# A change to a kernel

A Trainium2 kernel in Tile. Each change is traced through the code before it is run; then its result is given, and at the end why.

## The inputs

From the reference program:

~~~python
D_MODEL = 1024
BATCH = 1
SEQ = 512
DEPTH = 2
DEC_BATCH = 8
DEC_SEQ = 16
PAST_LEN = 256
CHUNK = 64
N_PREV_CHUNKS = 8
WINDOW = N_PREV_CHUNKS * CHUNK
BAND = (N_PREV_CHUNKS + 1) * CHUNK
N_HEADS = 8
HEAD_DIM = 64
ATTN_W = N_HEADS * HEAD_DIM
CONV_W = 512
CONV_K = 3
REL_CLIP = 128
N_REL = 2 * REL_CLIP + 1
D_FF = 2816
EPS = 1e-6
NEG_INF = -1e30
IN_COLS = 3 * CONV_W + 3 * ATTN_W + 2 * D_MODEL
kernel_name = "hybrid_shortconv_chunkband_macaron_step"
_drawn_inputs = setup_inputs
def setup_inputs(seed: int = 0) -> dict:
    key = jax.random.key(seed)
    ks = jax.random.split(key, 24)
    f32 = jnp.float32
    kv_rows = min(WINDOW, PAST_LEN)
    def nrm(k, shape, scale):
        return jax.random.normal(k, shape, f32) * scale
    def gain(k, shape):
        return 1.0 + 0.02 * jax.random.normal(k, shape, f32)
    return {
        "x_prompt": nrm(ks[0], (BATCH, SEQ, D_MODEL), 1.0),
        "x_sample": nrm(ks[1], (DEC_BATCH, DEC_SEQ, D_MODEL), 1.0),
        "cache_k": nrm(ks[2], (DEPTH, DEC_BATCH, kv_rows, N_HEADS, HEAD_DIM), 1.0),
        "cache_v": nrm(ks[3], (DEPTH, DEC_BATCH, kv_rows, N_HEADS, HEAD_DIM), 1.0),
        "state_conv": nrm(ks[4], (DEPTH, DEC_BATCH, CONV_K - 1, CONV_W), 1.0),
        "norm_ffn1": gain(ks[5], (DEPTH, D_MODEL)),
        "w_ffn1_gu": nrm(ks[6], (DEPTH, D_MODEL, 2 * D_FF), D_MODEL ** -0.5),
        "w_ffn1_down": nrm(ks[7], (DEPTH, D_FF, D_MODEL), D_FF ** -0.5),
        "norm_mix": gain(ks[8], (DEPTH, D_MODEL)),
        "w_in": nrm(ks[9], (DEPTH, D_MODEL, IN_COLS), D_MODEL ** -0.5),
        "b_gate": nrm(ks[10], (DEPTH, 2 * D_MODEL), 0.02),
        "w_conv": nrm(ks[11], (DEPTH, CONV_K, CONV_W), CONV_K ** -0.5),
        "rel_bias": nrm(ks[12], (DEPTH, N_HEADS, N_REL), 0.1),
        "w_conv_out": nrm(ks[13], (DEPTH, CONV_W, D_MODEL), CONV_W ** -0.5),
        "w_attn_out": nrm(ks[14], (DEPTH, ATTN_W, D_MODEL), ATTN_W ** -0.5),
        "w_o": nrm(ks[15], (DEPTH, D_MODEL, D_MODEL), D_MODEL ** -0.5),
        "norm_ffn2": gain(ks[16], (DEPTH, D_MODEL)),
        "w_ffn2_gu": nrm(ks[17], (DEPTH, D_MODEL, 2 * D_FF), D_MODEL ** -0.5),
        "w_ffn2_down": nrm(ks[18], (DEPTH, D_FF, D_MODEL), D_FF ** -0.5),
        "norm_final": gain(ks[19], (D_MODEL,)),
    }
def setup_inputs(seed=0):
    import zlib
    import numpy as np
    out = dict(_drawn_inputs(seed))
    spreads = {}
    factors = {'norm_ffn1': 3.304,
     'b_gate': 29.241,
     'rel_bias': 20.466,
     'norm_ffn2': 5.412,
     'norm_final': 8.049}
    for name, (base, spread) in spreads.items():
        noise = np.random.default_rng([zlib.crc32(name.encode()), seed]).standard_normal(out[name].shape)
        drawn = base * np.exp(spread * noise) if base else spread * noise
        out[name] = __import__('jax').numpy.asarray(drawn.astype(out[name].dtype))
    for name, factor in factors.items():
        out[name] = (out[name] * factor).astype(out[name].dtype)
    return out
~~~

## The kernel

This version passes the check below. Parts that the changes do not touch are left out, as marked.

~~~python
from contextlib import ExitStack
import numpy as np
import concourse.bass as bass
import concourse.tile as tile
from concourse import mybir
from concourse._compat import with_exitstack
from concourse.masks import make_identity
F32 = mybir.dt.float32
F32R = mybir.dt.float32r
AF = mybir.ActivationFunctionType
ALU = mybir.AluOpType
PSUM = bass.MemoryType.PSUM
P = 128
# ... lines 14 to 17 left out
NB = 8
TS = 16
T = SEQ + NB * TS
HT = T // 2
# ... lines 22 to 27 left out
KT = D // P
FT = FF // P
FH = FT // 2
CT = CW // P
# ... lines 32 to 37 left out
NP = KT // 2
# ... lines 39 to 42 left out
GROUPS = (T - FEAT) // P
# ... lines 44 to 51 left out
XT4, XN6, XT7, X21, X22, X11, XT5 = range(7)
# ... lines 53 to 59 left out
    at = 0
# ... lines 61 to 65 left out
    at, n = chunk_at(name, j)
    return n == 4 and at + n < FT
def ffn_order(name):
    chunks, plain = FFNS[name]
    out, held, j0 = [], [], 0
    for n in chunks:
        ms = list(range(KT)) if held else []
        step = max(2, -(-KT // n))
        for j in range(j0, j0 + n):
            out.append(("std" if j < plain else "gu", j))
            if ms and by_seven(name, held[0]):
                for _ in range((ROWS if n > 2 else (1, 1)).count(j - j0)):
                    out.append(("rows", (ms[:4], held)))
                    ms = ms[4:]
            elif ms:
                out.append(("down", [(m, held) for m in ms[:step]]))
                ms = ms[step:]
        held = list(range(j0, j0 + n))
# ... lines 84 to 87 left out
def mixer_order():
    mix = lambda *rows: ("mix", rows)
# ... lines 90 to 99 left out
def stages():
    out, done = [], []
    def end(kind):
# ... lines 103 to 107 left out
        held = 0
# ... lines 109 to 130 left out
        held = 0
        for what, _ in mixer_order():
# ... lines 133 to 143 left out
def two(ps):
    return ps[:, :, :HT]
def halves(t):
    return t.rearrange("p (a b) -> p a b", a=2)
@with_exitstack
def trunk(ctx: ExitStack, tc: tile.TileContext, xin, wst, small, pbias, samplebias, kcache, vcache, gfin,
          yout, yrows, ko, vo, co):
    nc = tc.nc
    PE, DVE, ACT, POOL, SP = nc.tensor, nc.vector, nc.scalar, nc.gpsimd, nc.sync
    cp = ctx.enter_context(tc.tile_pool(name="cp", bufs=1))
    xp = ctx.enter_context(tc.tile_pool(name="xp", bufs=1))
    hp = ctx.enter_context(tc.tile_pool(name="hp", bufs=KT))
    wp = ctx.enter_context(tc.tile_pool(name="wp", bufs=3))
    tp = ctx.enter_context(tc.tile_pool(name="tp", bufs=4))
    sp = ctx.enter_context(tc.tile_pool(name="sp", bufs=2))
    ps = ExitStack()
    banks = {}
    def layout(name, pairs):
        ps.close()
        banks.clear()
        for tag, n in (("acc", 2 * pairs), ("pr", 4 - 4 * pairs), ("att", 4)):
            if n:
                banks[tag] = ps.enter_context(
                    tc.tile_pool(name=f"{tag}{name}", bufs=n, space=PSUM, reuse_waits="tile"))
    ORDERED = {mybir.EngineType.PE, mybir.EngineType.DVE, mybir.EngineType.Activation}
    def acc(name):
        return banks["acc"].tile([P, 2, 512], F32, tag="acc", name=name)
# ... lines 171 to 175 left out
        return tp.tile([P, UW], F32, tag="t", name=name)[:, :T]
    def split(hi, lo, src):
        ACT.copy(hi, src)
        DVE.tensor_tensor(out=lo, in0=src, in1=hi.bitcast(F32), op=ALU.subtract)
# ... lines 180 to 188 left out
    inner, at = set(), 0
# ... lines 190 to 199 left out
    lent, lean, at = {}, set(), 0
    for name, (_, units) in zip([f"{k}{l}" for l in range(L) for k in "amb"], stages()):
# ... lines 202 to 220 left out
                raw = pool[0].tile([P, CH], F32, tag="raw", name=f"raw{n}", bufs=1)
            else:
                raw = wp.tile([P, CH], F32, tag="raw", name=f"raw{n}", bufs=3)
# ... lines 224 to 226 left out
    def add(out, a, b, op=ALU.add):
        DVE.tensor_tensor(out=out, in0=a, in1=b, op=op)
# ... lines 229 to 281 left out
        hi = wp.tile([P, CH], F32R, tag="whi", name=f"whi{i}", bufs=3)
        lo = wp.tile([P, CH], F32R, tag="wlo", name=f"wlo{i}", bufs=3)
# ... lines 284 to 290 left out
    def flush():
        for lo, src, hi in pending:
            DVE.tensor_tensor(out=lo, in0=src, in1=hi.bitcast(F32), op=ALU.subtract)
        pending.clear()
    used = [0]
    def slab(hold=False):
# ... lines 297 to 315 left out
    hold = [False]
    class Tiles:
# ... lines 318 to 320 left out
        def take(self):
            if self.at == self.n:
                self.cur, (kind, _, width) = slab(hold[0])
                assert kind == "plain"
                self.at, self.n = 0, width // P
            j = self.at
            self.at += 1
            return tuple(c[:, j * P : (j + 1) * P] for c in self.cur)
    tiles = Tiles()
# ... lines 330 to 332 left out
        ACT.activation(two(ps), halves(x[m]), AF.Copy, scale=scale)
    def multiply(ps, ws, xs, first, last, seeded=False):
        (wh, wl), (xh, xl) = ws, xs
        for j, (w, x) in enumerate(((wh, xh), (wh, xl), (wl, xh))):
            for a in range(2):
                PE.matmul(ps[:, a, :HT], w, x[a] if isinstance(x, tuple) else x[:, a * HT : (a + 1) * HT],
                          start=first and j == 0 and not seeded, stop=last and j == 2,
                          skip_group_check=seeded)
    def steps(ps, ops, at=(), seeded=False):
# ... lines 342 to 347 left out
    def product(ps, ops, at=(), seeded=False):
        for _ in steps(ps, ops, at, seeded):
            pass
# ... lines 351 to 376 left out
            raws.append(wp.tile([P, CH], F32, tag="raw", name="raw0", bufs=3))
# ... lines 378 to 406 left out
    class Stats:
# ... lines 408 to 432 left out
        def rows(ps, turned):
            for i in range(2):
                q = slice(i * HP, (i + 1) * HP)
                PE.matmul(ps[i], ones[q].to_broadcast([HP, P]), turned[q, : ps[i].shape[1]], start=True, stop=True)
# ... lines 437 to 443 left out
        DVE.tensor_tensor(out=halves(out), in0=two(ps), in1=halves(rr), op=ALU.mult)
    class Expand(Stats):
# ... lines 446 to 453 left out
        def final(self, m, square=True, late=False):
# ... lines 455 to 465 left out
            end = m == KT - 1
# ... lines 467 to 469 left out
            B = E[:, 0:3:2] if not odd else halves(tmp(f"xb{n}")) if late else O[:, 3:5]
# ... lines 471 to 483 left out
            else:
# ... lines 485 to 494 left out
                def rest():
                    ACT.copy(hi[:, 0:3], O[:, 0:3])
                    self.late.append((lo[:, 0:3], O[:, 0:3], hi[:, 0:3]))
                    if end:
                        self.flush()
# ... lines 500 to 506 left out
        def plain(self, m):
# ... lines 508 to 510 left out
            def low(lo, src, hi):
                DVE.scalar_tensor_tensor(out=lo, in0=src, scalar=g, in1=hi.bitcast(F32),
                                         op0=ALU.mult, op1=ALU.subtract)
# ... lines 514 to 518 left out
            hi, lo = (self.fp.tile([P, 7, HT], F32R, name=f"x{i}{n}", tag=f"x{i}{kp}") for i in ("hi", "lo"))
            self.ops.append((hi, lo))
            if kp % 2 == 0:
                self.side = [hp.tile([P, T], F32R, tag=f"h{i}", name=f"x2{i}{n}") for i in ("hi", "lo")]
# ... lines 523 to 552 left out
        def flush(self):
            for lo, src, hi in self.late:
                DVE.tensor_tensor(out=lo, in0=src, in1=hi.bitcast(F32), op=ALU.subtract)
            self.late.clear()
        def weights(self, m):
            if m == KT - 3:
                source(next(i for i in range(used[0], len(slabs)) if slabs[i][0] == "gu" and slabs[i][2] == 1))
            elif m == KT - 1:
                self.flush()
                ahead()
                flush()
                begin()
# ... lines 565 to 574 left out
        def total(self, ps):
            self.sums([self.ssum], ps)
# ... lines 577 to 585 left out
    def opening(fp, name, goff, n, pairs, tails):
        ACT.copy(early, epst)
        ex = Expand(fp, name, goff)
        h = []
        whi, wlo = (wp.tile([P, CH], F32R, tag=f"w{t}", name=f"w{t}0", bufs=3) for t in ("hi", "lo"))
# ... lines 591 to 619 left out
        def begun():
            ex.total(att(f"nps{name}"))
            ex.root()
            ex.diagonal()
        at = {2: {4: begun}, 3: {1: lambda: ex.spread([att(f"nbc{name}_{a}")[:, :HT] for a in range(2)])}}
# ... lines 625 to 661 left out
        ex.rest = None
        return ex
    def seven(n, bank, X, c1, u2, c5, first, second, third, last):
# ... lines 665 to 670 left out
        def weights():
            with tc.high_priority(offset=150):
                return chunk()
# ... lines 674 to 700 left out
    held = []
    def gate_up(fp, n, ex, first, tails, put, j, pair, later, at, halve):
# ... lines 703 to 709 left out
        every, most, end = range(NP), range(NP - 1), range(NP - 1, NP)
        g, u = tmp(f"g{n}"), tmp(f"u{n}")
        t1, t2 = slice(0, HT), slice(HT, T)
# ... lines 713 to 715 left out
        if first:
# ... lines 717 to 749 left out
            s2 = quiet()
# ... lines 751 to 776 left out
        else:
# ... lines 778 to 799 left out
            s2 = slab(True)[0]
# ... lines 801 to 811 left out
        DVE.tensor_tensor(out=g[:, t1], in0=pa, in1=rho[:, t1], op=ALU.mult)
# ... lines 813 to 815 left out
        def tail(weights=True):
# ... lines 817 to 831 left out
            if weights:
                ahead()
        tails.append(tail)
    class Pair:
# ... lines 836 to 838 left out
        def product(self, n, u, g, hi, lo, held=None):
            if self.E is None:
                z = self.E = self.fp.tile([P, 3, HT], F32, name=f"de{n}", tag="even", bufs=1)
                DVE.tensor_tensor(out=z[:, 0:3:2], in0=halves(u), in1=halves(g), op=ALU.mult)
                DVE.tensor_tensor(out=z[:, 1], in0=z[:, 0], in1=z[:, 2], op=ALU.subtract)
                at, kinds = slice(0, 2), (X11, XT5)
            else:
                z = self.O = self.fp.tile([P, 5, HT], F32, name=f"do{n}", tag="odd", bufs=1)
                DVE.tensor_tensor(out=z[:, 3:5], in0=halves(u), in1=halves(g), op=ALU.mult)
                at, kinds = slice(3, 5), (X21, X22)
                self.later.append(self)
                self.work = self.rest()
            flush()
            def parts():
                ACT.copy(halves(hi), z[:, at])
                self.low(halves(lo), halves(hi), z[:, at])
            self.keep(kinds, hi, lo)
            if held is None:
                parts()
            else:
                held.append(parts)
        def even(self, u):
# ... lines 861 to 863 left out
            hi, lo = (hp.tile([P, T], F32R, tag=f"h{i}", name=f"e{i}{n}") for i in ("hi", "lo"))
            add(self.A[:, 0], u[:, :HT], u[:, HT:], ALU.subtract)
            for a, z in enumerate((u[:, :HT], self.A[:, 0])):
                ACT.copy(halves(hi)[:, a], z)
                self.low(halves(lo)[:, a], halves(hi)[:, a], z)
            self.keep((X11, XT5), hi, lo)
        def odd(self, u):
            A, B = self.A, self.B
            hi, lo = (hp.tile([P, T], F32R, tag=f"h{i}", name=f"o{i}{self.name}") for i in ("hi", "lo"))
# ... lines 873 to 876 left out
            self.low(lo, hi, u)
            self.keep((X21, X22), hi, lo)
        def mixed(self):
            hi, lo = (hp.tile([P, T], F32R, tag=f"h{i}", name=f"t{i}{self.name}") for i in ("hi", "lo"))
            ACT.copy(halves(hi), self.B)
            self.low(halves(lo), halves(hi), self.B)
            self.keep((XN6, XT7), hi, lo)
# ... lines 884 to 886 left out
            self.low(lo, hi, self.A[:, 1])
            self.keep((XT4,), hi, lo)
        def low(self, lo, hi, z):
            DVE.tensor_tensor(out=lo, in0=z, in1=hi.bitcast(F32), op=ALU.subtract)
# ... lines 891 to 894 left out
        def rest(self):
            E, O = self.E, self.O
            for o, a, b in ((XN6, E[:, 1], O[:, 4]), (XT4, O[:, XN6], O[:, 3])):
                DVE.scalar_tensor_tensor(out=O[:, o], in0=a, scalar=-1.0, in1=b,
                                         op0=ALU.mult, op1=ALU.subtract)
            DVE.tensor_tensor(out=O[:, XT7], in0=O[:, 4], in1=E[:, 2], op=ALU.subtract)
            yield
            hi, lo = (hp.tile([P, T], F32R, tag=f"h{i}", name=f"t{i}{self.name}") for i in ("hi", "lo"))
            ACT.copy(halves(hi), O[:, 1:3])
            yield
            self.low(halves(lo), halves(hi), O[:, 1:3])
            self.keep((XN6, XT7), hi, lo)
            yield
            hi, lo = (self.fp.tile([P, HT], F32R, tag=f"t4{i}{self.i}", name=f"t4{i}{self.name}", bufs=1)
                      for i in ("hi", "lo"))
            ACT.copy(hi, O[:, 0])
            yield
            self.low(lo, hi, O[:, 0])
            self.keep((XT4,), hi, lo)
            yield
# ... lines 915 to 919 left out
    def down_rows(fp, n, ms, pairs, tails, later):
        A, B = (acc(f"d{i}{n}") for i in "ab")
        a, b = ([z[:, u, :HT] for u in range(2)] for z in (A, B))
        c = [att(f"dc{n}_{u}")[:, :HT] for u in range(2)]
        t1, t2 = slice(0, HT), slice(HT, T)
        second = ms[0] > 0
# ... lines 926 to 940 left out
        def stage(name, ps, scale=0.5):
            z = fp.tile([P, 2, HT], F32, tag="cap", name=f"{name}{n}", bufs=6)
            if ps is A:
                ACT.activation(z, two(A), AF.Copy, scale=scale)
# ... lines 945 to 948 left out
        def send(z, r, cols):
            for u in range(2):
                POOL.dma_start(x[ms[2 * u + r]][:, cols], z[:, u], accum_op=ALU.add)
        def take(ps, r, cols, scale=0.5):
            for u in range(2):
                xs = x[ms[2 * u + r]][:, cols]
                DVE.scalar_tensor_tensor(out=xs, in0=ps[u], scalar=scale, in1=xs, op0=ALU.mult, op1=ALU.add)
# ... lines 956 to 965 left out
        with soon():
            take(b, 0, t1)
# ... lines 968 to 970 left out
        mul(a, s1, 0, XN6, False)
        u2 = stage("u2_", A)
        mul(c, s1, 1, XT5, True)
        c5 = stage("c5_", c, -0.5)
        s2 = slab(True)[0]
        if second:
            tail()
        mul(a, s2, 0, XT7, False)
        with soon():
            take(a, 1, t2, -0.5)
        send(c5, 1, t2)
        flush()
        ahead()
        mul(c, s2, 1, X22, False)
        with soon():
            take(c, 0, t2)
        send(u2, 0, t2)
        s3 = slab(True)[0]
        ahead()
        mul(a, s3, 0, XT4, False)
        take(a, 1, t1, -0.5)
        flush()
    def ffn(name, fp, ex, goff, after, end=False):
# ... lines 994 to 998 left out
        hold[0] = True
        pds = {}
        def begun(name, j, m):
            pds[m] = acc(f"pd{name}_{j}_{m}")
            seed(pds[m], m, 2.0)
        def seeded_down(name, a, js, nxt):
            for m, _ in a:
                end = m == KT - 1
                pd = acc(f"pd{name}_{js[0]}_{m}") if end else pds.pop(m)
                if m == 0:
                    ws = [[tiles.take() for _ in js] for i in range(2)]
                    for p, w, ks in ((pd, ws[0], js[:-1]), (pds[1], ws[1], js[:2]),
                                     (pd, ws[0], js[-1:]), (pds[1], ws[1], js[2:])):
                        for j in ks:
                            multiply(p, w[j - js[0]], act[j], False, j == js[-1], True)
                elif m > 1:
                    product(pd, [act[j] for j in js], seeded=not end)
                if end:
                    DVE.scalar_tensor_tensor(out=halves(x[m]), in0=two(pd), scalar=0.5,
                                             in1=halves(x[m]), op0=ALU.mult, op1=ALU.add)
                    flush()
                    begin()
                else:
                    if m == KT - 3:
                        nxt.weights(m)
                    ACT.activation(halves(x[m]), two(pd), AF.Copy, scale=0.5)
                    if m + 2 < KT - 1:
                        begun(name, js[0], m + 2)
                    flush()
                nxt.final(m, late=m >= KT - 2)
        mode = ExitStack()
        free = max(plain, min(j for j in range(FT) if by_seven(name, j))) + 2
        def order(engines):
            mode.close()
            mode.enter_context(tc.manual_schedule(engines=engines))
        order(ORDERED)
        if plain:
            for i, j in enumerate(range(0, plain, 2)):
                pairs[j] = Pair(fp, f"{name}_{j}", i, later, None)
            ex = opening(fp, name, goff, plain, [pairs[j] for j in range(0, plain, 2)], tails)
        for what, a in ffn_order(name):
            if what == "gu" and a == free:
                order({mybir.EngineType.PE})
            if what == "cut":
                order(ORDERED)
            if what in ("std", "cut"):
                continue
            if what == "gu":
                pair = None
                if by_seven(name, a):
                    i, odd = divmod(a - chunk_at(name, a)[0], 2)
                    if not odd:
                        at = chunk_at(name, a)[0]
                        rows = at and by_seven(name, at - 1)
                        pairs[a] = Pair(fp, f"{name}_{a}", i, later, TURNS[i if rows else i + 2])
                    pair = pairs[a - odd]
                if after is not None and a == FT - 1 and chunks[-1] > 4:
                    for m in range(2):
                        begun(name, last, m)
                gate_up(fp, f"{name}_{a}", ex, a == plain, tails, act.__setitem__, a, pair, later,
                        a - chunk_at(name, a)[0], end and a >= last)
                continue
            if what == "rows":
                ms, js = a
                down_rows(fp, f"{name}_{js[0]}_{ms[0]}", ms, [pairs[j] for j in js[::2]], tails, later)
# ... lines 1064 to 1071 left out
            if end and js[0] == last:
# ... lines 1073 to 1077 left out
            for m, js in a:
                if js[0] == last and m < 2 and first_two:
                    if m == 0:
                        two_pd = [acc(f"pd{name}_{js[0]}_{i}") for i in range(2)]
                        ws = [[tiles.take() for _ in js] for i in range(2)]
                        for ks in (js[:-1], js[-1:]):
                            for p, w in zip(two_pd, ws):
                                for j in ks:
                                    multiply(p, w[j - js[0]], act[j], j == js[0], j == js[-1])
                    pd = two_pd[m]
                else:
                    pd = acc(f"pd{name}_{js[0]}_{m}")
                    product(pd, [act[j] for j in js])
                done = nxt and m == KT - 1
                if nxt:
                    nxt.weights(m)
                DVE.scalar_tensor_tensor(out=halves(x[m]), in0=two(pd), scalar=0.5,
                                         in1=halves(x[m]), op0=ALU.mult, op1=ALU.add)
                if not done:
                    flush()
                if nxt:
                    nxt.final(m)
        hold[0] = False
        if not nxt:
            flush()
        mode.close()
        return nxt
    def mixer(l, after):
        with tc.tile_pool(name=f"yp{l}", bufs=1, reuse_waits="tile") as yp, \
             tc.tile_pool(name=f"op{l}", bufs=1, reuse_waits="tile") as op:
            yas = yp.tile([P, CT, T], F32, name=f"ya{l}")
# ... lines 1109 to 1114 left out
            t1, t2 = slice(0, HT), slice(HT, T)
            cs = st.caps[:, t1], st.caps[:, t2], op.tile([P, HT], F32, name=f"c5{l}")
# ... lines 1117 to 1121 left out
            with tc.tile_pool(name=f"mp{l}", bufs=2, reuse_waits="tile") as mp:
                cn = mp.tile([P, CT, 2 * (1 + NB)], F32, name=f"cn{l}", bufs=1)
                rr2 = mp.tile([P, T], F32, name=f"rr2{l}", bufs=1)
                def pair(n, *given):
                    return seven(f"{l}_{n}", pr, ops.X, *cs, *given)
                def upper(u):
                    return lambda pb: add(u[:, t1], pb, cs[0]), lambda pc: add(u[:, t2], pc, cs[1])
                def lower(g, scale=-1.0):
# ... lines 1130 to 1132 left out
                    def second(pa):
                        add(g[:, t2], pa, cs[2])
                        by(t2, g[:, t2])
# ... lines 1136 to 1145 left out
                def gate_pair(m):
                    u, g = gates[m], gates[m + 1] = tmp(f"g{l}_{m}"), tmp(f"g{l}_{m + 1}")
                    def third():
                        DVE.tensor_tensor(out=u, in0=u, in1=rr, op=ALU.mult)
                    return both(f"g{m}", u, g, third, lambda: None)
                def others():
# ... lines 1152 to 1154 left out
                            yield from conv(l, i, pair, upper, cs[2], rr2, cn, ycs[i])
                        u, g = tmp(f"b{l}_{c}"), tmp(f"b{l}_{c + 1}")
                        def third():
                            DVE.tensor_tensor(out=u, in0=u, in1=rr, op=ALU.mult)
                            DVE.tensor_tensor(out=ycs[c], in0=ycs[c], in1=u, op=ALU.mult)
                        def last():
                            DVE.tensor_tensor(out=ycs[c + 1], in0=ycs[c + 1], in1=g, op=ALU.mult)
                        yield from both(f"b{c}", u, g, third, last)
                    POOL.dma_start(co[l], cn)
                    yield from gate_pair(0)
# ... lines 1165 to 1192 stand in the diff
            self.l, self.h = l, h
            self.ts = [tuple(pool.tile([P, 3, HT], F32R, name=f"t{i}{l}_{kp}") for i in ("hi", "lo"))
                       for kp in range(NP)]
            self.a = [halves(z) for z in first]
            self.b = [halves(second[kp % len(second)]) for kp in range(NP)]
            t1, t2 = slice(0, HT), slice(HT, T)
            of_h = lambda odd, c: lambda kp: tuple(z[:, c] for z in h[2 * kp + odd])
            made = lambda i: lambda kp: tuple(z[:, i] for z in self.ts[kp])
            self.X = {"11": of_h(0, t1), "T5": of_h(0, t2), "21": of_h(1, t1), "22": of_h(1, t2),
                      "N6": made(0), "T7": made(1), "T4": made(2)}
# ... lines 1203 to 1217 left out
        def late(self, kp):
# ... lines 1219 to 1225 left out
    def outputs(l, gp, X, st, cs, ycp, yas, sigmoid, gates):
        rr, t1, t2 = st.rr, slice(0, HT), slice(HT, T)
        spare = [gp.tile([P, 2, T], F32, name=f"mm{l}_{i}") for i in range(2)]
        ycs = [z[:, i] for z in ycp for i in range(2)]
        mm = [spare[i // 2][:, i % 2] for i in range(CT)] + ycs
        stage = [halves(st.caps)] + [gp.tile([P, 2, HT], F32, name=f"rs{l}_{i}") for i in range(2)]
        apart[0] = gp
        lend_one(after_mix[slabs[used[0]][1]])
        X11, X21, X22, XN6, XT5, XT7, XT4 = (X[i] for i in ("11", "21", "22", "N6", "T5", "T7", "T4"))
# ... lines 1235 to 1241 left out
        def gate_pair(m, at):
            n = f"{l}_{m}"
            pa, pb, pc = (att(f"q{i}{n}")[:, :HT] for i in "abc")
            s0 = quiet()
            block(pa, s0, 0, X11, every, True, True)
            ACT.copy(c1, pa)
            due()
            u, g = gates[m], gates[m + 1] = tmp(f"g{n}"), tmp(f"g{n}_1")
            prep(used[0] + 1)
            flush()
            at[0]()
            block(pb, s0, 1, X21, every, True, True)
            add(u[:, t1], pb, c1)
            s1 = slab(True)[0]
            flush()
            block(pa, s1, 0, XN6, every, False, True)
            ACT.copy(u2, pa)
            block(pc, s1, 1, XT5, every, True, True)
            ACT.copy(c5, pc)
            at[1]()
            s2 = slab(True)[0]
            block(pa, s2, 0, XT7, every, False, True)
            add(g[:, t2], pa, c5)
            DVE.tensor_tensor(out=g[:, t2], in0=g[:, t2], in1=rr[:, t2], op=ALU.mult)
            flush()
            ahead()
            at[2]()
            block(pc, s2, 1, X22, every, False, True)
            add(u[:, t2], pc, u2)
            s3 = slab(True)[0]
            DVE.tensor_tensor(out=u, in0=u, in1=rr, op=ALU.mult)
            lates.append(lambda: sigmoid(u, m))
            if m == 2:
                for i in range(2):
                    sigmoid(gates[i], i)
            block(pa, s3, 0, XT4, every, False, True)
            DVE.tensor_tensor(out=g[:, t1], in0=pa, in1=rr[:, t1], op=ALU.mult)
            lates.append(lambda: sigmoid(g, m + 1, -1.0))
            flush()
        def parts(pool, tag, name, src):
            hi, lo = (pool.tile([P, T], F32R, tag=f"{tag}{i}", name=f"{name}{i}") for i in ("hi", "lo"))
            split(hi, lo, src)
            return hi, lo
        def out(m, y, then=None, post=None):
            due()
            py = acc(f"py{l}_{m}")
            product(py, y)
# ... lines 1289 to 1291 left out
            if m < KT:
                DVE.tensor_tensor(out=halves(mm[m]), in0=two(py), in1=halves(g), op=ALU.mult)
            else:
                DVE.tensor_tensor(out=halves(g), in0=two(py), in1=halves(g), op=ALU.mult)
# ... lines 1296 to 1299 left out
        yc, ya = [], []
        mo = [None] * KT
        srcs = [yas[:, c, :] for c in range(CT)]
        x, moves = {}, []
        def take(y, name, cs, srcs):
            for c in cs:
                y.append(parts(gp, f"y{c}", f"{name}{l}_{c}", srcs[c]))
        def take_even(c):
            y = tuple(gp.tile([P, T], F32R, tag=f"y{c}{i}", name=f"ya{l}_{c}{i}") for i in ("hi", "lo"))
            split(*(z[:, t1] for z in y), srcs[c][:, t1])
            ya.append(y)
# ... lines 1311 to 1317 stand in the diff
            z = ycp[i].rearrange("p c (a b) -> p (c a) b", a=2)
            e1, e2, o1, o2 = (z[:, k] for k in range(4))
            add(e1, e1, e2, ALU.subtract)
            add(e2, o2, e2, ALU.subtract)
# ... lines 1322 to 1331 stand in the diff
            yield
            low(lo, e1, hi)
            yield
        za = yas.rearrange("p (i c) (a b) -> p i (c a) b", i=2, a=2)
        def mix(n):
            e1, e2, o1, o2 = (za[:, :, k] for k in range(4))
            if n == 0:
                add(e1, e1, e2, ALU.subtract)
            elif n == 1:
                add(e2, o2, e2, ALU.subtract)
            else:
                minus(*((o2, e1) if n == 2 else (o1, o2)))
# ... lines 1344 to 1351 stand in the diff
                    ACT.copy(hi, z)
        def rest(*ks):
            for k in ks:
                for hi, lo, z in place(k):
                    low(lo, z, hi)
# ... lines 1357 to 1366 stand in the diff
            a, b = ([z[:, u, :HT] for u in range(2)] for z in (A, B))
            c = [att(f"rc{n}_{u}")[:, :HT] for u in range(2)]
            s1, s2, s5 = stage
            def mul(ps, s, half, k, start):
                for u in range(2):
                    for i in range(2):
                        kp = half * NP + 2 * u + i
                        wh, wl = (z[:, kp * P : (kp + 1) * P] for z in s)
                        xh, xl = kind(name, i, k)
                        for j, (w, x_) in enumerate(((wh, xh), (wh, xl), (wl, xh))):
                            PE.matmul(ps[u], w, x_, start=start and i == 0 and j == 0,
                                      stop=i == 1 and j == 2, skip_group_check=True)
            def gated(r, src, t, scale=None):
                for u in range(2):
                    g = gs[2 * r + u][:, t]
                    if scale is None:
                        DVE.tensor_tensor(out=g, in0=src[u], in1=g, op=ALU.mult)
                    else:
                        DVE.scalar_tensor_tensor(out=g, in0=src[u], scalar=scale, in1=g,
                                                 op0=ALU.mult, op1=ALU.mult)
            def moved(r):
                for u in range(2):
                    ACT.copy(mm[ms[2 * r + u]], gs[2 * r + u])
            w = quiet()
            mul(a, w, 0, X11, True)
            ACT.copy(s1, two(A))
# ... lines 1393 to 1395 left out
            if first:
                first()
            mul(b, w, 1, X21, True)
            add(s1, two(B), s1)
            w = slab(True)[0]
            flush()
            mul(a, w, 0, XN6, False)
            ACT.copy(s2, two(A))
            gated(0, [s1[:, u] for u in range(2)], t1)
            if mid:
                mid()
            mul(c, w, 1, XT5, True)
            for u in range(2):
                ACT.copy(s5[:, u], c[u])
            w = slab(True)[0]
            mul(a, w, 0, XT7, False)
# ... lines 1412 to 1418 stand in the diff
            for u in range(2):
                add(s2[:, u], c[u], s2[:, u])
            w = slab(True)[0]
            gated(0, [s2[:, u] for u in range(2)], t2)
            mul(a, w, 0, XT4, False)
            if not end:
                flush()
            gated(1, a, t1, -1.0)
            if name == "co":
                lates.append(lambda: moved(0))
                moves.append(lambda: moved(1))
            if end:
                flush()
        def total(*ms):
            for m in ms:
                add(mm[m], mm[m], gates[KT + m])
        def begun(*ms):
            for m in ms:
                mo[m] = tuple(hp.tile([P, T], F32R, tag=f"h{i}", name=f"m{l}_{m}{i}") for i in ("hi", "lo"))
        def given(*ms):
            for m in ms:
                split(*mo[m], mm[m])
        none = lambda: None
        def going(*zs):
            return lambda: [next(z) for z in zs]
        gate_pair(2, [none, none, lambda: take(yc, "yc", range(CT), ycs)])
        z = [mixed(i) for i in range(2)]
        room("co")
        out(0, yc, None, going(z[0]))
        out(1, yc, None, going(*z))
        out(2, yc, None, going(*z))
        out(3, yc, None, going(z[1]))
# ... lines 1451 to 1464 stand in the diff
        given(4)
        total(6, 7)
        given(5, 6, 7)
        return mo
    def attention(l, h, norms, stats, ops, mp, yas, ycp, both, others):
        rr = norms.rr
        npair = H // 2
        nt = T // P
        NQ = SEQ // P
        KS = PAST + TS
        bd = mp.tile([P, NB, npair, 2 * TS], F32, name=f"bd{l}", bufs=1)
        POOL.memset(bd, 0.0)
        ks = mp.tile([P, npair, NB * TS], F32, name=f"ks{l}", bufs=1)
        qa, ka = {}, {}
        def qk(p):
# ... lines 1480 to 1487 left out
            def keys():
                POOL.dma_start(ko[l, :, p, :], k)
                POOL.tensor_copy(ks[:, p, :], k[:, SEQ:])
# ... lines 1491 to 1518 left out
        for make, kp in ((ops.early, 0), (ops.early, 1), (ops.early, 2), (ops.late, 0), (ops.early, 3),
                         (ops.late, 1), (ops.late, 2), (ops.late, 3)):
            make(kp)
        for i, _ in enumerate(qk(0)):
# ... lines 1523 to 1527 left out
        weights = {}
        def scores(p):
# ... lines 1530 to 1539 left out
            for rows in ((3,), (1,), (0, 2)):
                pss = [(pr if rows == (1,) else att)(f"pss{l}_{hh}_{rows[0]}") for hh in heads]
                spans, o = [], 0
                for i in rows:
# ... lines 1544 to 1560 left out
        def weigh(hh, s, st):
# ... lines 1562 to 1565 left out
            weights[hh] = s
        order = 0, 1, 3, 2
        width = [P * (NQ - j) for j in range(NQ)]
        at = {j: sum(width[i] for i in order[:n]) for n, j in enumerate(order)}
        turned = {}
        def turn(p, first=None):
# ... lines 1572 to 1575 left out
            def blocks(ps, e, js):
                s = weights[2 * p + e]
# ... lines 1578 to 1582 left out
            def take(copy, e, js, ps):
                n = sum(width[j] for j in js)
                with soon():
                    copy(pt[e][:, at[js[0]] : at[js[0]] + n], ps[:, :n])
            parts = ((0,), (DVE.tensor_copy,) * 2), ((1, 3), (DVE.tensor_copy, ACT.copy))
            if first is not None:
                parts = (((3, 2), (DVE.tensor_copy, ACT.copy)),) if first else (
                    parts[0], ((1,), (ACT.copy, DVE.tensor_copy)))
            for js, copies in parts:
                for e in range(2):
                    ps = (pr if first and not e else att)(f"ptp{l}_{2 * p + e}_{js[0]}")
                    blocks(ps, e, js)
                    take(copies[e], e, js, ps)
            if first is not None:
# ... lines 1597 to 1600 left out
            for e in range(2):
                take(DVE.tensor_copy, e, (2,), ps[:, e * width[2] :])
# ... lines 1603 to 1639 left out
        held = {}
        def sscores(b):
# ... lines 1642 to 1650 left out
            rows = slice(b * TS, (b + 1) * TS)
            vn = mp.tile([P, SEQ], F32, name=f"vn{n}", tag="bias")[:, :AW]
            POOL.memset(vn, 0.0)
            SP.dma_start(vn[:TS], vnew[rows])
            for e, kc in enumerate(kcs):
                POOL.tensor_copy(kc[:, :, PAST:], ks[:, e * npair // 2 : (e + 1) * npair // 2, rows])
# ... lines 1657 to 1729 left out
    def conv(l, c, pair, upper, c5, rr2, cn, y):
        n = f"{l}_{c}"
        t1, t2 = slice(0, HT), slice(HT, T)
# ... lines 1733 to 1736 left out
        first, half = upper(ct)
# ... lines 1738 to 1747 left out
        yield from pair(f"cv{c}", first, lambda pa: add(y[:, t2], pa, c5), third,
# ... lines 1749 to 1759 left out
    class Final:
        def __init__(self):
            self.st = Stats("f")
            self.ssum = pool[0].tile([P, FEAT], F32, tag="ssum", name="fsum", bufs=1)
            self.acc = sp.tile([P, 2 * GROUPS], F32, tag="facc", name="facc", bufs=1)
            self.root = sp.tile([P, 3 * GROUPS], F32, tag="froot", name="froot", bufs=1)
        def all(self, ops):
            ws = [slab(hold[0])[0] for _ in ops]
            flush()
            layout("e", 0)
            self.g = wp.tile([P, D], F32, tag="raw", name="gfin", bufs=3)
# ... lines 1771 to 1773 left out
            self.rows = [[pr(f"prow{i}{h}") for h in range(2)] for i in range(2)]
            self.y = [pool[0].tile([P, D], F32, tag="raw", name="yrow0", bufs=1)]
            self.y += [wp.tile([P, D], F32, tag="raw", name=f"yrow{i}", bufs=3) for i in range(1, GROUPS)]
            for m in range(KT):
                self.product(m, ops, ws)
                self.take(m)
# ... lines 1780 to 1789 left out
            self.half(0, 0, ops, ws)
# ... lines 1791 to 1793 left out
            self.half(0, 1, ops, ws)
            self.square(0, 1)
            st.spread([att(f"nbcf{i}")[:, : FEAT // 2] for i in range(2)], self.ssum, rr)
            self.rows.append([att(f"prow2{h}") for h in range(2)])
# ... lines 1798 to 1801 left out
            self.rest(0)
            for k in range(1, 4):
                self.out(k, rr)
            self.half(1, 0, ops, ws)
# ... lines 1806 to 1825 left out
        def product(self, m, ops, ws):
            self.pd = att(f"pdf{m}")[:, :FEAT]
            for k, ((xh, xl), (wh, wl)) in enumerate(zip(ops, ws)):
                for j, (w, z) in enumerate(((wh, xh), (wh, xl), (wl, xh))):
                    PE.matmul(self.pd, w[:, m * P : (m + 1) * P], z[:, :FEAT], start=k == 0 and j == 0,
                              stop=k == len(ops) - 1 and j == 2)
        def take(self, m):
            xm = x[m][:, :FEAT]
            add(xm, self.pd, xm)
            if m > 1:
                add(self.ssum, self.ssum, self.sq)
            self.sq = self.ssum if m == 0 else tmp(f"sqf{m}")[:, :FEAT]
            ACT.activation(self.sq, xm, AF.Square)
# ... lines 1839 to 1874 left out
        def rest(self, i, n=1):
            w = D // 2 // n
            for o in range(n):
                c = slice(o * w, (o + 1) * w)
                ACT.activation(self.y[i][:, c], self.y[i][:, c], AF.Copy, scale=self.column(i, 2))
                (ACT if o == n - 1 and i else SP).dma_start(yrows[i][:, c], self.y[i][:, c])
# ... lines 1881 to 1886 left out
    def open_pool(name):
        pool[0] = fp.enter_context(tc.tile_pool(name=name, bufs=1, reuse_waits="tile"))
    layout("f", 1)
    for l in range(L):
        if l == 0:
            open_pool("fp")
            ex = None
# ... lines 1894 to 1898 left out
        ex = mixer(l, after)
        if l < L - 1:
            ex = ffn(f"b{l}", pool[0], ex, 0,
# ... lines 1902 to 1909 left out
def _stream(i):
# ... lines 1911 to 1917 left out
    for l in range(L):
        def ffn(name, gu, down):
# ... lines 1920 to 1922 left out
            for what, a in ffn_order(name):
# ... lines 1924 to 1933 left out
                elif what == "rows":
                    parts.append(chunks(held))
                    held = []
                    ms, js = a
# ... lines 1938 to 1948 left out
        rows = {"q": q, "k": k, "B": _cols(B), "C": _cols(C), "V": _cols(V), "g": _cols(g),
                "co": _cols(i["w_conv_out"][l]), "ao": _cols(i["w_attn_out"][l]), "o": _cols(i["w_o"][l])}
        held = []
        for what, m in mixer_order():
# ... lines 1953 to 1958 left out
            elif what == "rows":
                out.append(chunks(held))
                held = []
                name, ms = m
# ... lines 1963 to 1988 left out
_OUTS = {
# ... lines 1990 to 1995 left out
def kernel(**inputs):
# ... lines 1997 to 2009 left out
    y, yr, ko, vo, co = (np.asarray(r[f"out_{n}"]) for n in _OUTS)
# ... lines 2011 to 2025 left out
~~~

## The check

Each version is built for the chip and then run in the instruction-level simulator with its race detector on. The run must end, and the outputs must be finite and agree with the reference within bounds. A version can fail by a data race, a semaphore race, a deadlock, NaN or inf, wrong values, a read of memory that it has not written, or a refusal by the build. The simulator fills memory that was never written with NaN and refuses most reads of bytes that still belong to an earlier tile. Tile gives a tile its slot at its first write; tiles of one tag take their slots in the order in which the code first writes them, while other ready work may be reordered; a deadlock over slots is found when the kernel is built.

## Change 1, to the kernel above

~~~diff
--- before.py
+++ after.py
@@ -1165,28 +1165,29 @@
                 with tc.manual_schedule(engines={mybir.EngineType.PE}):
                     attention(l, h, st, stats, ops, mp, yas, ycp, both, others())
             layout(f"g{l}", 1)
-            with tc.tile_pool(name=f"gp{l}", bufs=1, reuse_waits="tile") as gp, \
-                 tc.manual_schedule(engines=ORDERED):
+            order = ExitStack()
+            order.enter_context(tc.manual_schedule(engines=ORDERED))
+            with tc.tile_pool(name=f"gp{l}", bufs=1, reuse_waits="tile") as gp:
                 hold[0] = True
                 mo = outputs(l, gp, ops.X, st, cs, ycp, yas, sigmoid, gates)
         ex = after()
-        with tc.manual_schedule(engines=ORDERED):
-            hold[0] = True
-            first = [acc(f"po{l}_{m}") for m in range(2)]
-            ws = [[tiles.take() for _ in mo] for _ in first]
-            for ks in ((0, 2, 1, 3), range(KT // 2, KT)):
-                for p, w in zip(first, ws):
-                    for k in ks:
-                        multiply(p, w[k], mo[k], k == 0, k == KT - 1)
-            for m in range(KT):
-                po = first[m] if m < 2 else acc(f"po{l}_{m}")
-                if m > 1:
-                    product(po, mo)
-                ex.weights(m)
-                DVE.tensor_tensor(out=halves(x[m]), in0=two(po), in1=halves(x[m]), op=ALU.add)
-                if m < KT - 1:
-                    flush()
-                ex.final(m)
+        hold[0] = True
+        first = [acc(f"po{l}_{m}") for m in range(2)]
+        ws = [[tiles.take() for _ in mo] for _ in first]
+        for ks in ((0, 2, 1, 3), range(KT // 2, KT)):
+            for p, w in zip(first, ws):
+                for k in ks:
+                    multiply(p, w[k], mo[k], k == 0, k == KT - 1)
+        for m in range(KT):
+            po = first[m] if m < 2 else acc(f"po{l}_{m}")
+            if m > 1:
+                product(po, mo)
+            ex.weights(m)
+            DVE.tensor_tensor(out=halves(x[m]), in0=two(po), in1=halves(x[m]), op=ALU.add)
+            if m < KT - 1:
+                flush()
+            ex.final(m)
+        order.close()
         return ex
     class Operands:
         def __init__(self, l, pool, h, first, second):
@@ -1311,7 +1312,9 @@
         def low(lo, z, hi):
             DVE.tensor_tensor(out=lo, in0=z, in1=hi.bitcast(F32), op=ALU.subtract)
         def room(name):
-            x[name] = tuple(gp.tile([P, 2, 3, HT], F32R, tag=f"x{i}", name=f"x{i}{name}{l}") for i in ("hi", "lo"))
+            for k in EXTRA:
+                x[name, k] = tuple(gp.tile([P, 2, HT], F32R, tag=f"x{EXTRA.index(k)}{i}",
+                                           name=f"x{i}{name}{l}_{EXTRA.index(k)}") for i in ("hi", "lo"))
         def minus(out, a):
             DVE.scalar_tensor_tensor(out=out, in0=a, scalar=-1.0, in1=out, op0=ALU.mult, op1=ALU.subtract)
         def mixed(i):
@@ -1322,10 +1325,12 @@
             minus(o2, e1)
             minus(o1, o2)
             yield
-            hi, lo = (u[:, i] for u in x["co"])
-            ACT.copy(hi, z[:, 1:])
+            for k in EXTRA:
+                ACT.copy(x["co", k][0][:, i], z[:, 1 + EXTRA.index(k)])
             yield
-            low(lo, z[:, 1:], hi)
+            for k in EXTRA:
+                hi, lo = (u[:, i] for u in x["co", k])
+                low(lo, z[:, 1 + EXTRA.index(k)], hi)
             yield
             hi, lo = (u[:, t2] for u in yc[2 * i])
             ACT.copy(hi, e1)
@@ -1344,8 +1349,7 @@
         def place(k):
             if k == XT5:
                 return [(*(u[:, t2] for u in ya[2 * i]), za[:, i, 0]) for i in range(2)]
-            c = EXTRA.index(k)
-            return [(*(u[:, :, c] for u in x["ao"]), za[:, :, 1 + c])]
+            return [(*x["ao", k], za[:, :, 1 + EXTRA.index(k)])]
         def high(*ks):
             for k in ks:
                 for hi, _, z in place(k):
@@ -1357,10 +1361,10 @@
         EXTRA = XT7, XT4, XN6
         def kind(name, i, k):
             if k in EXTRA:
-                return tuple(z[:, i, EXTRA.index(k)] for z in x[name])
+                return tuple(z[:, i] for z in x[name, k])
             hi, lo = (yc if name == "co" else ya)[2 * i + (k in (X21, X22))]
             return tuple(z[:, t2 if k in (X22, XT5) else t1] for z in (hi, lo))
-        def rows(name, ms, first, mid=None, late=None, end=False):
+        def rows(name, ms, first, mid=None, late=None, end=False, defer=False):
             n = f"{name}{l}_{ms[0]}"
             gs = [gates[m + (KT if name == "ao" else 0)] for m in ms]
             B, A = (acc(f"r{i}{n}") for i in "ba")
@@ -1412,7 +1416,10 @@
             add(s5, two(A), s5)
             flush()
             ahead()
-            gated(1, [s5[:, u] for u in range(2)], t2, -1.0)
+            if defer:
+                moves.append(lambda: gated(1, [s5[:, u] for u in range(2)], t2, -1.0))
+            else:
+                gated(1, [s5[:, u] for u in range(2)], t2, -1.0)
             if late:
                 late()
             mul(c, w, 1, X22, False)
@@ -1451,14 +1458,15 @@
         gate_pair(4, [going(*z), going(*z), none])
         gate_pair(6, [none] * 3)
         rows("co", (4, 5, 6, 7), None)
-        gate_pair(8, [lambda: moves[0](), lambda: (take_even(0), take(ya, "ya", [1], srcs)),
+        gate_pair(8, [none, lambda: (moves[0](), take_even(0), take(ya, "ya", [1], srcs)),
                       lambda: (take_even(2), take(ya, "ya", [3], srcs))])
         room("ao")
-        gate_pair(10, [lambda: (mix(0), mix(1)), lambda: (mix(2), high(XT5)),
-                       lambda: (mix(3), rest(XT5), high(XN6))])
-        rows("ao", (0, 1, 2, 3), lambda: rest(XN6), lambda: (high(XT7), rest(XT7)), lambda: (high(XT4), rest(XT4)))
-        gate_pair(12, [lambda: total(0, 1), none, lambda: total(2, 3)])
-        gate_pair(14, [none, lambda: (begun(*range(4)), given(0, 2)), none])
+        gate_pair(10, [lambda: (mix(0), mix(1)), lambda: (mix(2), high(XT5), high(XN6)),
+                       lambda: (mix(3), rest(XN6), high(XT7))])
+        rows("ao", (0, 1, 2, 3), lambda: (rest(XT5), high(XT4)), lambda: rest(XT7), lambda: rest(XT4), False, True)
+        gate_pair(12, [lambda: total(0, 1), moves[1], lambda: total(2)])
+        pre = lambda: total(3)
+        gate_pair(14, [pre, lambda: (begun(*range(4)), given(0, 2)), none])
         rows("ao", (4, 5, 6, 7), None, lambda: given(1, 3), None, True)
         begun(*range(4, KT))
         total(4, 5)
~~~

### Trace

1. Hunks in order.
 - Hunk 1 (mixer): one `ExitStack` named `order` holds `manual_schedule(engines=ORDERED)` from before the `gp` pool until after the output projection. It replaces two separate blocks. `gp` and the outer pools now close, and `after()` now runs, inside it.
 - Hunk 2 (`room`): two tiles [P,2,3,HT], tags `xhi`/`xlo`, become six tiles [P,2,HT], tags `x0hi` to `x2lo`, keyed `x[name, k]`.
 - Hunk 3 (`mixed`): three copies and three subtractions replace one of each.
 - Hunk 4 (`place`): returns the tiles of `x["ao", k]`.
 - Hunk 5 (`kind`, `rows`): new key, new parameter `defer`.
 - Hunk 6: one `gated` call may be appended to `moves`.
 - Hunk 7: calls of `moves`, `high`, `rest` and `total` move between the gate pairs and `rows`.

2. Hunk 1. Is `order` already used for something else that is reached here? The `order` in `attention` and the one in `ffn` are locals of those functions, and `order.close()` comes before `return ex`. The body of the projection loop is only dedented: `first`, `ws`, `multiply`, `ex.weights`, `ex.final` keep their order. PE, DVE and ACT keep program order over a longer span. Such an order can deadlock where a tile's first write is written before the last access of the tile whose slot it needs. The pools `gp`, `op`, `yp` have all their printed accesses before `after()`. The body of `after` is left out, so nothing is claimed from it.

3. Hunk 2, space. T = 512 + 8·16 = 640 and HT = 320. Before: 2 tiles of 2·3·320·4 = 7680 bytes, 15360 in all. After: 6 tiles of 2560 bytes, 15360 in all. No growth.

4. Hunk 2, names. `EXTRA = XT7, XT4, XN6` is assigned after `def room` but before `room("co")` is called, so the closure finds it. Inside `outputs` these names are rebound by `X11, X21, ... = (X[i] for i in ...)` to functions. Functions hash and compare by identity, so `x[name, k]` and `EXTRA.index(k)` work.

5. Hunk 3, values. `z` is [P,4,HT] with e1, e2, o1, o2 at 0 to 3. The old copy put `z[:, 1:]` at places 0, 1, 2. The new one copies `z[:, 1 + EXTRA.index(k)]`: XT7 gets e2, XT4 gets o1, XN6 gets o2, the same mapping. For i = 0 and 1, `x["co", k][0][:, i]` is [P,HT], like its source. Both halves of every tile are written, hi on ACT and lo on DVE. The number of `yield`s is unchanged, so the `going(...)` calls meet the same steps. `room("co")` precedes the first `out`, hence the first step.

6. Hunks 4 and 5, shapes. `za` is [P,2,4,HT], so `za[:, :, 1 + c]` is [P,2,HT] and matches the tiles. `kind` takes `z[:, i]`, [P,HT], as the moving operand of 320 columns, within one bank.

7. Slots of the `x` tags. Each tag has one buffer: the co tile, then the ao tile. Co's last readers are the matmuls of `rows("co", (4, 5, 6, 7), None)`. The first ao write is `high(XN6)` in `gate_pair(10)`, written later. No cycle follows from that order.

8. Is each ao operand written before its matmul? In `gate_pair(10)`: at[0] runs mix(0), mix(1); at[1] runs mix(2), high(XT5), high(XN6); at[2] runs mix(3), rest(XN6), high(XT7). In `rows`: first runs rest(XT5) and high(XT4), mid runs rest(XT7), late runs rest(XT4).
 - XN6 (o2, final after mix(2)): hi and lo are both done before `mul(a, w, 0, XN6, False)`. mix(3) only reads o2.
 - XT5: hi in at[1], lo in `first()`, ahead of `mul(c, w, 1, XT5, True)`.
 - XT7 (e2, final after mix(1)): hi in at[2], lo in `mid()`, which runs before XT5 and XT7.
 - XT4 (o1, final after mix(3)): hi in `first()`, lo in `late()`, ahead of `mul(a, w, 0, XT4, False)`.
 All four close. The original halves are taken by `take_even` and `take` in `gate_pair(8)`, before any `mix` overwrites `yas`.

9. `moves`. Is index 1 right? `rows("co", ...)` is printed once and appends `moved(1)` as `moves[0]`. `rows("ao", (0, 1, 2, 3), ...)` with `defer` appends `moves[1]`. The list for `gate_pair(12)` is built after that call, so the bare `moves[1]` exists. The second ao call leaves `defer` false.

10. The deferred `gated`. It reads `s5` and multiplies `gates[10]` and `gates[11]`, columns t2. `s5` is `stage[2]`, a gp tile of its own. `gate_pair(12)` writes c1, u2 and c5, which are the halves of `st.caps` and an `op` tile. `s5` is next written by `ACT.copy(s5[:, u], c[u])` in the second ao `rows`, after `gate_pair(14)`. No PSUM operand is deferred. `total(2)` (at[2] of pair 12) and `total(3)` (at[0] of pair 14) come after at[1] of pair 12. `given(0, 2)` and `given(1, 3)` come later still.

11. Slots of tag `t`, four buffers. Gates 8 to 11 fill them. In pair 12 gate 12 is first written after at[0], where total(0, 1) makes the last reads of gates 8 and 9. Gate 14 is first written by `add(u[:, t1], pb, c1)` after at[0] of pair 14. By then total(2) and total(3) have read gates 10 and 11 for the last time. Had total(3) stood in at[2] there, gate 15 would have been written first in DVE order; it stands in at[0].

12. Moving `moves[0]()` to at[1] of pair 8 keeps gates 6 and 7 while gate 8 is first written. Is a slot free? `moved(0)` sits in `lates` and frees gates 4 and 5 at `due()`, before that write. `due` is left out. The pairs append two sigmoids per call of it, which fits a list emptied at each call. Gates 8 and 9 take those two slots, and 6 and 7 are freed before pair 10. `mm[6]` and `mm[7]` are read only by `total(6, 7)`.

13. Weighing. No operand changes engine or memory kind, every new key has a writer before its reader, and no space grows. The riskiest new access is the delayed `gated` on `s5` and gates 10 and 11. It is closed by `gate_pair(12, [lambda: total(0, 1), moves[1], lambda: total(2)])` together with `pre` in at[0] of pair 14. What remains open is the joined schedule around the unseen `after()`. The forecast is a pass.

Verdict before the run: it passes the check (chance of passing: 83 in 100).

### Result

The version passed the check. It also gave the right result on a Trainium2 chip.

## Why change 1 passed

A near version deadlocked:

~~~text
DeadlockException: Deadlock detected!
Tile g0_12_8445 (needed by I-8468, InstTensorTensor from kernel.py::228) is waiting for a slot of tag 't' of pool 'tp' (bufs=4); all of that tag's slots are held by g0_10_1_8170, g0_10_8169, g0_8_1_8015, g0_8_8014.
Tile raw112_8647 (needed by I-8648, InstDMACopy from kernel.py::225) is waiting for a slot of tag 'raw' of pool 'wp' (bufs=3); all of that tag's slots are held by raw109_8386, raw110_8501, raw111_8521.
If the tiles on a line above must be live at the same time, raise bufs= for their tag or give some of them another tag.
  line 2018, in kernel: with tile.TileContext(nc) as tc:
~~~

From that version to this one:

~~~diff
--- before.py
+++ after.py
@@ -1427,8 +1427,5 @@
                 add(s2[:, u], c[u], s2[:, u])
             w = slab(True)[0]
-            if defer:
-                moves.append(lambda: gated(0, [s2[:, u] for u in range(2)], t2))
-            else:
-                gated(0, [s2[:, u] for u in range(2)], t2)
+            gated(0, [s2[:, u] for u in range(2)], t2)
             mul(a, w, 0, XT4, False)
             if not end:
@@ -1468,7 +1465,7 @@
                        lambda: (mix(3), rest(XN6), high(XT7))])
         rows("ao", (0, 1, 2, 3), lambda: (rest(XT5), high(XT4)), lambda: rest(XT7), lambda: rest(XT4), False, True)
-        gate_pair(12, [moves[1], moves[2], lambda: total(0, 1)])
-        pre = lambda: total(2)
-        gate_pair(14, [pre, lambda: (begun(*range(4)), given(0, 2)), lambda: total(3)])
+        gate_pair(12, [lambda: total(0, 1), moves[1], lambda: total(2)])
+        pre = lambda: total(3)
+        gate_pair(14, [pre, lambda: (begun(*range(4)), given(0, 2)), none])
         rows("ao", (4, 5, 6, 7), None, lambda: given(1, 3), None, True)
         begun(*range(4, KT))
~~~

The weakest point is the four slots of tag `t`. Before pair 12 they hold gates 8, 9, 10 and 11. Gate 12 is first written by `add(u[:, t1], pb, c1)`, which stands on DVE after `at[0]()`. The last reads of gates 8 and 9 are in `total(0, 1)`, also on DVE, where `ORDERED` keeps program order. The line that keeps this right is `gate_pair(12, [lambda: total(0, 1), moves[1], lambda: total(2)])`: the reads come first.

The near version put `total(0, 1)` in `at[2]`, behind that `add`. It also deferred `gated(0, ...)`, which multiplies gates 8 and 9 and has to precede their total. Its message agrees: `g0_12_8445` (I-8468, InstTensorTensor) waits for `t`, held by `g0_8_8014`, `g0_8_1_8015`, `g0_10_8169` and `g0_10_1_8170`. The `raw112_8647` wait is likely a consequence.

Only `gated(1, ...)` is deferred now, on gates 10 and 11. `total(2)` in pair 12 and `pre` in pair 14 free those before gates 14 and 15 are first written. The near version's `lambda: total(3)` in `at[2]` of pair 14 would likely have blocked gate 15 too (not run).

The deciding rule comes from the code's order, with the message confirming it: where both stand on one ordered engine, a slot's last read must precede the first write that waits for it.

The trace in hindsight. The forecast was right. Step 11 decided it: four buffers filled by gates 8 to 11, and `total(0, 1)` in `at[0]` ahead of gate 12's first write. Its remark on `total(3)` in `at[2]` describes what the near version also had.

One sentence of step 12 is false: `mm[6]` and `mm[7]` are read not only by `total(6, 7)` but also by `given(5, 6, 7)`, which splits them afterwards. It does no harm, since both reads come long after `moves[0]` writes them. Recounted: 2 tiles of 7680 bytes and 6 of 2560 both give 15360; `moves[1]` is the first deferred `gated`.

Step 12 rested on `due`, which is left out, and step 10 on the unprinted unpacking of `cs`; step 2 left the body of `after` open. The pass settles that the joined schedule builds without a deadlock and that moving `moves[0]` did no harm. The right result on the chip settles the values for that run.

To carry over. When a change delays work on rotating tiles of one tag under an ordered engine schedule, list the last read of each held tile and the first write of the next one, and check that enough last reads stand earlier in that engine's order.
